# A change to a kernel

A Trainium2 kernel in Tile. Each change is traced through the code before it is run; then its result is given, and at the end why.

## The inputs

From the reference program:

~~~python
D_MODEL = 1024
BATCH = 1
SEQ = 1024
DEPTH = 2
N_MIXERS = 2
N_GDN_LAYERS = (DEPTH + 1) // 2
N_SSD_LAYERS = DEPTH // 2
CONV_K = 4
EPS = 1e-6
GDN_H_QK = 8
GDN_H_V = 16
GDN_DK = 128
GDN_DV = 128
GDN_QK_W = GDN_H_QK * GDN_DK
GDN_V_W = GDN_H_V * GDN_DV
GDN_CONV_C = 2 * GDN_QK_W + GDN_V_W
GDN_IN_W = GDN_CONV_C + GDN_V_W + 2 * GDN_H_V
GDN_CHUNK = 64
SSD_D_INNER = 2 * D_MODEL
SSD_HEADDIM = 64
SSD_H = SSD_D_INNER // SSD_HEADDIM
SSD_N = 128
SSD_G = 8
SSD_R = SSD_H // SSD_G
SSD_CONV_C = SSD_D_INNER + 2 * SSD_G * SSD_N
SSD_IN_W = SSD_D_INNER + SSD_CONV_C + SSD_H
SSD_CHUNK = 128
kernel_name = "hybrid_gdn_mamba2_interleaved"
_first_inputs = setup_inputs
_narrow_inputs = setup_inputs
~~~

The reference program's inputs, by name, type and shape:

~~~text
x: float32 [1, 1024, 1024]
norm_w: float32 [2, 1024]
gdn_w_in: float32 [1, 1024, 6176]
gdn_conv_w: float32 [1, 4, 4096]
gdn_a_log: float32 [1, 16]
gdn_dt_bias: float32 [1, 16]
gdn_norm_w: float32 [1, 128]
gdn_w_out: float32 [1, 2048, 1024]
ssd_w_in: float32 [1, 1024, 6176]
ssd_conv_w: float32 [1, 4, 4096]
ssd_conv_b: float32 [1, 4096]
ssd_dt_bias: float32 [1, 32]
ssd_a_log: float32 [1, 32]
ssd_d: float32 [1, 32]
ssd_norm_w: float32 [1, 2048]
ssd_w_out: float32 [1, 2048, 1024]
final_norm_w: float32 [1024]
~~~

## The kernel

This version passes the check below. Parts that the changes do not touch are left out, as marked.

~~~python
from contextlib import ExitStack
import concourse.bass as bass
import concourse.tile as tile
from concourse import mybir
from concourse._compat import with_exitstack
from concourse.masks import make_identity
F32 = mybir.dt.float32
F32R = mybir.dt.float32r
AF = mybir.ActivationFunctionType
ALU = mybir.AluOpType
AX = mybir.AxisListType
PSUM = bass.MemoryType.PSUM
EPS = 1e-6
P = 128
T = 1024
D = 1024
NT = T // P
KT = D // P
@with_exitstack
def hybrid_trunk(
    ctx: ExitStack,
    tc: tile.TileContext,
# ... lines 23 to 25 left out
):
    nc = tc.nc
    x, out = x[0], out[0]
    gw_in, gw_out = gdn_w_in[0], gdn_w_out[0]
    sw_in, sw_out = ssd_w_in[0], ssd_w_out[0]
    const = ctx.enter_context(tc.tile_pool(name="const", bufs=1))
    apool = ctx.enter_context(tc.tile_pool(name="apool", bufs=2))
    wring = ctx.enter_context(tc.tile_pool(name="wring", bufs=3))
    cv = ctx.enter_context(tc.tile_pool(name="cv", bufs=2))
    st = ctx.enter_context(tc.tile_pool(name="st", bufs=3))
    psum = ctx.enter_context(tc.tile_pool(name="psum", bufs=2, space=PSUM))
    def ps(tag, bufs):
        return psum.tile([P, 512], F32, tag=tag, name=f"ps_{tag}", bufs=bufs)
    ps_proj = lambda: ps("proj", 2)
    ps_pt = lambda: ps("pt", 2)
    ps_tr = lambda: ps("tr", 2)
    ps_sc = lambda: ps("sc", 2)
    ident = const.tile([P, P], F32, tag="ident", name="ident")
    make_identity(nc, ident)
    ones = const.tile([P, P], F32, tag="ones", name="ones")
    nc.gpsimd.memset(ones, 1.0)
    tri = const.tile([P, P], F32, tag="tri", name="tri")
    nc.gpsimd.affine_select(out=tri, in_=ones, pattern=[[1, P]], compare_op=ALU.is_ge,
                            fill=0.0, base=0, channel_multiplier=-1)
    expo = const.tile([P, 16], F32, tag="expo", name="expo")
    nc.gpsimd.memset(expo[:, 0:8], -0.5)
    nc.gpsimd.memset(expo[:, 8:16], 0.5)
    neg_half, pos_half = expo[:, 0:8], expo[:, 8:16]
    def turn_pe(dst, src, eye):
        nc.tensor.transpose(dst, src, eye)
    def load_t(rows, tag):
        n = sum(r.shape[0] for r in rows)
        stage = cv.tile([P, 512], F32, tag="acc", name=f"stage_{tag}", bufs=3)
        o = 0
        for r in rows:
            nc.sync.dma_start(stage[o:o + r.shape[0], 0:P], r)
            o += r.shape[0]
        pt = ps_pt()
        turn_pe(pt[:, 0:n], stage[0:n, 0:P], ident[0:n, 0:n])
        dst = const.tile([P, n], F32, tag=tag, name=tag)
        nc.vector.tensor_copy(dst, pt[:, 0:n])
        return dst
    x1d = [tc.dram_tile([P, D], F32, name=f"x1d{n}") for n in range(NT)]
    def split(hi, lo, src):
        nc.scalar.copy(hi, src)
        nc.vector.tensor_tensor(out=lo, in0=src, in1=hi.bitcast(F32), op=ALU.subtract)
    def load_nw(pool, row):
        t = pool.tile([P, D], F32, tag="nw", name="nw", bufs=1)
        nc.sync.dma_start(t, row.partition_broadcast(P))
        return t
    def rms_rows(pool, xrow, nw):
        xn = pool.tile([P, D], F32, tag="xn", name="xn")
        ss = st.tile([P, 1], F32, tag="ss", name="ss")
        nc.scalar.activation(xn, xrow, AF.Square, accum_out=ss)
        r = st.tile([P, 1], F32, tag="rr", name="rr")
        nc.gpsimd.tensor_scalar(out=r, in0=ss, scalar1=1.0 / D, scalar2=EPS, op0=ALU.mult, op1=ALU.add)
        nc.gpsimd.tensor_tensor(out=r, in0=r, in1=neg_half[:, 0:1], op=ALU.pow)
        nc.vector.scalar_tensor_tensor(out=xn, in0=xrow, scalar=r, in1=nw, op0=ALU.mult, op1=ALU.mult)
        return xn
    def rms_first(sq, xrow, c):
        ss = st.tile([P, 2], F32, tag="ss2", name="ss2", bufs=NT)
        nc.scalar.activation(sq, xrow[:, c * 512:(c + 1) * 512], AF.Square, accum_out=ss[:, 0:1])
        nc.gpsimd.tensor_scalar(out=ss[:, 0:1], in0=ss[:, 0:1], scalar1=1.0 / D, scalar2=EPS, op0=ALU.mult,
                                op1=ALU.add)
        return ss
    def rms_second(xrow, xn, ss, nw, emit, c):
        cs = slice(c * 512, c * 512 + 512)
        nc.scalar.activation(xn[:, cs], xrow[:, cs], AF.Square, accum_out=ss[:, 1:2])
        r = st.tile([P, 1], F32, tag="rr", name="rr")
        nc.gpsimd.tensor_scalar(out=r, in0=ss[:, 1:2], scalar1=1.0 / D, scalar2=ss[:, 0:1], op0=ALU.mult, op1=ALU.add)
        nc.gpsimd.tensor_tensor(out=r, in0=r, in1=neg_half[:, 0:1], op=ALU.pow)
        for kh in range(2):
            cs = slice(kh * 512, kh * 512 + 512)
            nc.vector.scalar_tensor_tensor(out=xn[:, cs], in0=xrow[:, cs], scalar=r, in1=nw[:, cs], op0=ALU.mult,
                                           op1=ALU.mult)
            emit(kh, xn[:, cs])
    def hid_tiles(pool):
        hid = {}
        tg = {"h": ("a0", "a1"), "l": ("a2", "a3")}
        for hl in "hl":
            for kh in range(2):
                for th in range(2):
                    hid[hl, kh, th] = pool.tile([P, 4, 512], F32R, tag=tg[hl][kh],
                                                name=f"hid_{hl}{kh}{th}", bufs=2)
        return hid
    def to_hid(kh, xn, hid, n):
        pt = (ps_tr, ps_sc)[kh]()
        for j in range(4):
            turn_pe(pt[:, j * P:(j + 1) * P], xn[:, j * P:(j + 1) * P], ident)
        th, o = n // 4, (n % 4) * P
        pv = pt.rearrange("p (j t) -> p j t", t=P)
        split(hid["h", kh, th][:, :, o:o + P], hid["l", kh, th][:, :, o:o + P], pv)
    def load_w(w_in, col0, nco):
        res = []
        for kh in range(2):
            raw = wring.tile([P, 4, P], F32, tag="wr", name="wr", bufs=3)
            nc.sync.dma_start(raw[:, :, 0:nco],
                              w_in[kh * 512:(kh + 1) * 512, col0:col0 + nco].rearrange("(k p) c -> p k c", p=P))
            hi = wring.tile([P, 4, P], F32R, tag="wh", name="wh")
            lo = wring.tile([P, 4, P], F32R, tag="wl", name="wl")
            split(hi[:, :, 0:nco], lo[:, :, 0:nco], raw[:, :, 0:nco])
            res.append((hi, lo))
        return res
    def proj_halves(w_in, col0, hid, consume, nco=P):
        w = load_w(w_in, col0, nco)
        def half(th):
            pt = ps_proj()
            due = list(later)
            later.clear()
            for kh in range(2):
                hi, lo = w[kh]
                xh, xl = hid["h", kh, th], hid["l", kh, th]
                for j in range(4):
                    first, last = kh == 0 and j == 0, kh == 1 and j == 3
                    nc.tensor.matmul(pt[0:nco], hi[:, j, 0:nco], xh[:, j, :], start=first, stop=False)
                    nc.tensor.matmul(pt[0:nco], hi[:, j, 0:nco], xl[:, j, :], start=False, stop=False)
                    nc.tensor.matmul(pt[0:nco], lo[:, j, 0:nco], xh[:, j, :], start=False, stop=last)
            for f in due:
                f()
            consume(th, pt)
        for th in range(2):
            yield half(th)
    later = []
    def flush():
        for f in later:
            f()
        later.clear()
    def silu2(dst, src):
        th = cv.tile([P, 512], F32, tag="th", name="th")
        nc.scalar.activation(th, src, AF.Tanh, scale=0.5)
        nc.vector.scalar_tensor_tensor(out=dst, in0=th, scalar=1.0, in1=src, op0=ALU.add, op1=ALU.mult)
    def conv_halves(w_in, col0, hid, cw, ti, bias, emit):
        raws = []
        def consume(th, pt):
            raw = cv.tile([P, 515], F32, tag="raw", name="raw", bufs=3)
# ... lines 161 to 166 left out
            acc = cv.tile([P, 512], F32, tag="acc", name="acc", bufs=3)
# ... lines 168 to 177 left out
    def load_zw(pool, w_in, col0, tags, bufs):
        zh = pool.tile([P, KT, 256], F32R, tag=tags[0], name="zh", bufs=bufs)
        zl = pool.tile([P, KT, 256], F32R, tag=tags[1], name="zl", bufs=bufs)
        for k2 in range(4):
            raw = wring.tile([P, 2, 256], F32, tag="wr", name="wr", bufs=3)
            nc.sync.dma_start(raw, w_in[k2 * 256:(k2 + 1) * 256, col0:col0 + 256].rearrange("(k p) c -> p k c", p=P))
            split(zh[:, 2 * k2:2 * k2 + 2, :], zl[:, 2 * k2:2 * k2 + 2, :], raw)
        return zh, zl
    def z_chunk(pool, hid, zw, n, z=None):
        zh, zl = zw
        pt = ps_proj()[:, 0:256]
        th, o = n // 4, (n % 4) * P
# ... lines 190 to 195 left out
        tz = pool.tile([P, 256], F32, tag="tz", name="tz", bufs=1)
        if z is None:
            z = pool.tile([P, 256], F32, tag="z", name="z", bufs=2)
        nc.scalar.activation(tz, pt, AF.Tanh, scale=0.5)
# ... lines 200 to 215 left out
    def gates(pool, tmp, w_in, col0, hid, nm, nh, a0, finish):
        n = nh * NT
        raw = tmp[:, 0:T]
        wraw = wring.tile([P, KT, 32], F32, tag="wr", name="wraw", bufs=3)
        nc.sync.dma_start(wraw, w_in[:, col0:col0 + 32].rearrange("(k p) c -> p k c", p=P))
        w = wring.tile([P, KT, 64], F32R, tag="wh", name="wg")
        split(w[:, :, 0:32], w[:, :, 32:64], wraw)
        for th in range(2):
# ... lines 224 to 233 left out
        pt = ps_pt()
# ... lines 235 to 241 left out
        def gt(tag):
            return pool.tile([P, nh, NT], F32, tag=tag, name=f"{tag}_{nm}", bufs=1)
# ... lines 244 to 272 left out
    G = {}
    def gc_rows(pool, tag, gcr, h, n4, bufs):
        t = pool.tile([P, 4, P], F32, tag=tag, name="gcrow", bufs=bufs)
        nc.sync.dma_start(t.rearrange("p n c -> p (n c)"), gcr[h, n4 * 512:(n4 + 1) * 512].partition_broadcast(P))
        nc.gpsimd.affine_select(out=t, in_=t, pattern=[[0, 4], [1, P]], compare_op=ALU.is_ge,
                                fill=-1e30, base=0, channel_multiplier=-1)
        return t
    def weight_sums(w_out, nm, which):
        X = lambda c, k: w_out[k * 1024:(k + 1) * 1024, c * 512:(c + 1) * 512]
        parts = {"s1": ((1, 0), (1, 1)), "s2": ((1, 0), (1, 1), (0, 0)), "s3": ((0, 0), (1, 0)),
                 "s4": ((0, 1), (1, 0), (1, 1), (0, 0))}
        forms = {f"x{c}{k}": X(c, k) for c in range(2) for k in range(2)}
        parts = {f: parts[f] for f in which}
        for f in parts:
            forms[f] = tc.dram_tile([1024, 512], F32, name=f"wo_{nm}{f}")
        def steps():
            for q in range(4):
                r = slice(q * 256, (q + 1) * 256)
                for i in range(4):
                    for f, p in parts.items():
                        if i < len(p):
                            src, dst = X(*p[i])[r, :], forms[f][r, :]
                            if i == 0:
                                d = nc.gpsimd.dma_start(dst, src)
                            else:
                                d = nc.gpsimd.dma_start(dst, src, accum_op=ALU.add)
                            tc.keep_in_program_order(d)
                            yield
        return forms, steps()
    def out_proj(yd, X, made, resid):
        tok = lambda t, p: p + 4 * (1 - t)
        sums = {}
        wf = ("x00", "s1", "s2", "x01", "s3", "s4", "x11")
        U = lambda: [ps_proj(), ps_proj(), ps_pt(), ps_pt()]
        V = lambda: [ps_tr(), ps_tr(), ps_sc(), ps_sc()]
        N1, W1 = [], []
        def load_y(k, t, j, tag="acc"):
            yr = cv.tile([P, 515], F32, tag=tag, name="yr", bufs=3)[:, 0:512]
            nc.sync.dma_start(yr, yd[k, 1 - t][j * P:(j + 1) * P, :])
            return yr
# ... lines 313 to 328 left out
        def load_x(f, j):
            raw = wring.tile([P, 512], F32, tag=("wr", "wh", "wl")[ring_at[0] % 3], name="wr", bufs=3)
            ring_at[0] += 1
            nc.sync.dma_start(raw, X[f][j * P:(j + 1) * P, :])
            return raw
        def w_form(f, j):
            if f in X:
                return load_x(f, j)
            add = lambda d, a, b: nc.gpsimd.tensor_tensor(out=d, in0=a, in1=b, op=ALU.add)
            d = W1[j // 4][:, j % 4, :]
            if f == "s1":
                add(d, load_x("x10", j), load_x("x11", j))
            else:
                add(d, d, load_x("x00", j))
            return d
        def pieces(i, j, ring, Tt):
            raw = w_form(wf[i], j)
            wh, wl, yh, yl = ring(j)
            split(wh, wl, raw)
            split(yh, yl, y_form(i, j, Tt))
            return wh, wl, yh, yl
        def mac(pt, pc, p, first, last):
            wh, wl, yh, yl = pc
            c = slice(p * P, (p + 1) * P)
            nc.tensor.matmul(pt, yh[:, c], wh, start=first, stop=False)
            nc.tensor.matmul(pt, yh[:, c], wl, start=False, stop=False)
            nc.tensor.matmul(pt, yl[:, c], wh, start=False, stop=last)
        def product(i, banks, ring, Tt=None):
            for j in range(KT):
                pc = pieces(i, j, ring, Tt)
                for p in range(4):
                    mac(banks[p], pc, p, j == 0, j == KT - 1)
                yield
        def in_a(tags):
            def ring(j):
                a = apool.tile([P, 4, 512], F32R, tag=tags[j % len(tags)], name="wy", bufs=2)
                return [a[:, q, :] for q in range(4)]
            return ring
        M = []
        def early():
            M.extend(apool.tile([P, 4, 512], F32, tag="a0", name="M", bufs=2) for _ in range(2))
            N1.extend(apool.tile([P, 4, 512], F32, tag="a1", name="N1", bufs=2) for _ in range(2))
            if not made:
                W1.extend(apool.tile([P, 4, 512], F32, tag="a3", name="W1", bufs=2) for _ in range(2))
            for i in range(2):
                banks = U()
                yield from product(i, banks, in_a(("a2", "a3") if made else ("a2",)))
                for p in range(4):
                    nc.scalar.copy(M[i][:, p, :], banks[p])
        def rest(npool, nw, on_rows, before_last=lambda: None):
            rows = {t: [npool.tile([P, D], F32, tag="xr", name="xrow", bufs=NT) for _ in range(4)] for t in range(2)}
            Tt = npool.tile([P, 8, 512], F32, tag="T", name="Tt", bufs=1)
            u, m = M
            half = lambda t, p, c: rows[t][p][:, c * 512:(c + 1) * 512]
            def fetch(t, c):
                for p in range(4):
                    tc.keep_in_program_order(nc.sync.dma_start(half(t, p, c),
                                                               resid(tok(t, p))[:, c * 512:(c + 1) * 512]))
            def ring(j):
                return [npool.tile([P, 512], F32R, tag=t, name=t, bufs=4) for t in ("woh", "wol", "yh", "yl")]
            def put(t, p, c, pt, op):
                v = half(t, p, c)
                if op == ALU.add:
                    nc.vector.tensor_tensor(out=v, in0=pt, in1=v, op=ALU.add)
                else:
                    nc.vector.tensor_tensor(out=v, in0=v, in1=pt, op=ALU.subtract)
            def put_u(t, p, c, op, of=u, eng=nc.gpsimd):
                v = half(t, p, c)
                eng.tensor_tensor(out=v, in0=v, in1=of[:, p, :], op=op)
            def grow(p, pt):
                nc.vector.tensor_tensor(out=u[:, p, :], in0=pt, in1=u[:, p, :], op=ALU.add)
            def finish(t, p, c):
                xrow = rows[t][p]
                on_rows(tok(t, p), xrow, lambda emit: rms_second(xrow, npool.tile([P, D], F32, tag="xn", name="xn"),
                                                                 sums[t, p], nw, emit, c))
            def first(t, p, c):
                sums[t, p] = rms_first(npool.tile([P, 512], F32, tag="sq", name="sq", bufs=1), rows[t][p], c)
            def d01():
                for p in range(4):
                    put_u(0, p, 0, ALU.add)
                for p in range(4):
                    put_u(1, p, 1, ALU.subtract, m, nc.vector)
                    put_u(1, p, 0, ALU.add, m)
            def d2(p, pt):
                grow(p, pt)
                put_u(1, p, 0, ALU.add)
            def d3(p, pt):
                put(0, p, 0, pt, ALU.add)
                first(0, p, 0)
            def d4(p, pt):
                grow(p, pt)
                put_u(1, p, 1, ALU.subtract)
                first(1, p, 1)
                put_u(0, p, 1, ALU.subtract)
            def d5(p, pt):
                put(1, p, 0, pt, ALU.add)
                finish(1, p, 0)
            for i, done in ((2, d2), (3, d3), (4, d4), (5, d5)):
                banks = V() if i % 2 else U()
                for j, _ in enumerate(product(i, banks, ring, Tt)):
                    if (i, j) == (2, 1):
                        fetch(0, 0)
                        fetch(1, 1)
                        fetch(1, 0)
                    if (i, j) == (2, 4):
                        d01()
                    if (i, j) == (3, 3):
                        fetch(0, 1)
# ... lines 437 to 441 left out
            for j in range(4):
                pc = pieces(6, j, ring, Tt)
                for p in range(4):
                    mac(banks[p], pc, p, j == 0, False)
            pcs = [pieces(6, j, ring, Tt) for j in range(4, KT)]
            for p in range(4):
                for j in range(4):
                    mac(banks[p], pcs[j], p, False, j == 3)
                put(0, p, 1, banks[p], ALU.subtract)
                finish(0, p, 1)
        return early(), rest
    hid = hid_tiles(apool)
    with tc.tile_pool(name="nrm0", bufs=2) as nrm:
        xrows = []
        for n in range(NT):
            xrow = nrm.tile([P, D], F32, tag="xrow", name="xrow", bufs=NT)
            nc.sync.dma_start(xrow, x[n * P:(n + 1) * P, :])
            xrows.append(xrow)
            if n == 0:
                nw = load_nw(nrm, norm_w[0])
        for n in range(NT):
            xn = rms_rows(nrm, xrows[n], nw)
            for kh in range(2):
                to_hid(kh, xn[:, kh * 512:kh * 512 + 512], hid, n)
    cw_gdn = load_t([gdn_conv_w[0].rearrange("k (t p) -> (k t) p", p=P)], "cw_gdn")
    cw_ssd = load_t([ssd_conv_w[0].rearrange("k (t p) -> (k t) p", p=P)], "cw_ssd")
# ... lines 468 to 471 left out
    gnw_half = const.tile([P, 1], F32, tag="gnw", name="gnw_half")
    nc.vector.tensor_scalar_mul(gnw_half, vecs[:, 48:49], 0.5)
    def bcast(row, n, tag):
        t = const.tile([P, n], F32, tag=tag, name=tag)
        nc.sync.dma_start(t, row.partition_broadcast(P))
        return t
    neg_a = {}
# ... lines 479 to 485 left out
    dskip = bcast(ssd_d[0], 32, "dskip")
    def y_dram(nm):
        return {(k, t): tc.dram_tile([1024, 512], F32, name=f"{nm}{k}{t}") for k in range(2) for t in range(2)}
    def y_cut(yd, g, n):
        return yd[g // 4, n // 4][(g % 4) * 256:(g % 4 + 1) * 256, (n % 4) * P:(n % 4 + 1) * P]
    yd0, yd1 = y_dram("y0d"), y_dram("y1d")
    wo0, steps0 = weight_sums(gw_out, "g", ("s3", "s4"))
    wo1, steps1 = weight_sums(sw_out, "s", ("s1", "s2", "s3", "s4"))
    early0, rest0 = out_proj(yd0, wo0, False, lambda n: x[n * P:(n + 1) * P, :])
    early1, rest1 = out_proj(yd1, wo1, True, lambda n: x1d[n])
    with tc.tile_pool(name="gw", bufs=2) as gw:
        def g_finish(gt, ba, sp, kdec, egc, neggc):
            kd, eg, negc, nbeta = gt("kd"), gt("eg"), gt("negc"), gt("nbeta")
            nc.vector.tensor_copy(kd, kdec)
            nc.vector.tensor_copy(eg, egc)
            nc.vector.tensor_scalar_mul(negc, egc, -1.0)
            nc.scalar.activation(nbeta.rearrange("p h n -> p n h"), ba[:, :, 0:16], AF.Tanh, scale=0.5)
            nc.vector.tensor_scalar(out=nbeta, in0=nbeta, scalar1=-0.5, scalar2=-0.5, op0=ALU.mult, op1=ALU.add)
            return dict(kdec=kd, egc=eg, negc=negc, nbeta=nbeta)
        GS = [dict() for _ in range(8)]
        def l_tile(tag, bufs, rows, hd, n):
            lt = gw.tile([P, P], F32, tag=tag, name="lt", bufs=bufs)
            nc.scalar.activation(lt, rows[:, n % 4, :], AF.Exp, bias=Gg["neggc"][:, hd, n:n + 1])
            return lt
        def k_halves(g):
            kT = GS[g]["kT"] = [gw.tile([P, 512], F32, tag="kT", name="kT", bufs=4) for _ in range(2)]
            yield from conv_halves(gw_in, 1024 + g * P, hid, cw_gdn, 8 + g, None,
                                   lambda th, acc: silu2(kT[th], acc))
        def k_products(g):
            kT = GS[g]["kT"]
            nte = GS[g]["nte"] = gw.tile([P, 16, P], F32, tag="nte", name="nte")
            sk2 = st.tile([P, NT], F32, tag="sk2", name="sk2")
            nbp = st.tile([P, 2, NT], F32, tag="nbp", name="nbp")
            rk = st.tile([P, NT], F32, tag="rk", name="rk")
            for q4 in range(2):
                rows = [gc_rows(gw, "gcr", Gg["gcr"], 2 * g + h, q4, 4) for h in range(2)]
                pk = ps_pt()
                for j in range(4):
                    kc = kT[q4][:, j * P:(j + 1) * P]
                    nc.tensor.matmul(pk[:, j * P:(j + 1) * P], kc, kc, start=True, stop=True)
                ns = slice(q4 * 4, q4 * 4 + 4)
                for j in range(4):
                    n = q4 * 4 + j
                    nc.vector.scalar_tensor_tensor(out=nte[:, n, :], in0=pk[:, j * P:(j + 1) * P], scalar=1.0,
                                                   in1=ident, op0=ALU.mult, op1=ALU.mult, accum_out=sk2[:, n:n + 1])
                nc.vector.tensor_scalar_add(sk2[:, ns], sk2[:, ns], 4.0 * EPS)
                nc.vector.reciprocal(rk[:, ns], sk2[:, ns])
                nc.vector.tensor_tensor(out=nbp[:, :, ns], in0=nbeta[:, 2 * g:2 * g + 2, ns],
                                        in1=rk[:, ns].unsqueeze(1).broadcast_to([P, 2, 4]), op=ALU.mult)
                yield
                for j in range(4):
                    n = q4 * 4 + j
                    for h in range(2):
                        nc.vector.scalar_tensor_tensor(out=nte[:, h * 8 + n, :], in0=pk[:, j * P:(j + 1) * P],
                                                       scalar=nbp[:, h, n:n + 1],
                                                       in1=l_tile("LP", 4, rows[h], 2 * g + h, n),
                                                       op0=ALU.mult, op1=ALU.mult)
                if q4 == 0:
                    yield
            bp = GS[g]["bp"] = st.tile([P, 2, NT], F32, tag="bp", name="bp")
            nc.vector.tensor_scalar_mul(bp, nbp, -1.0)
            skh = GS[g]["skh"] = st.tile([P, NT], F32, tag="skh", name="skh")
            nc.gpsimd.tensor_tensor(out=skh, in0=sk2, in1=pos_half, op=ALU.pow)
            nc.gpsimd.tensor_scalar(out=skh, in0=skh, scalar1=0.5, scalar2=None, op0=ALU.mult)
        def inverse(g):
# ... lines 551 to 556 left out
            X = gw.tile([P, 32, 32], F32, tag="inv4", name="X")
# ... lines 558 to 560 left out
            Dt = gw.tile([P, 16, 32], F32, tag="inv2", name="Dt")
# ... lines 562 to 565 left out
            for s in range(30, -1, -1):
                r0 = (s + 1) // 2
                nr, nj = 16 - r0, 32 - s
                tm = gw.tile([P, 512], F32, tag="inv2", name="tm")
# ... lines 570 to 577 left out
            Ds = gw.tile([P, 16, 64], F32, tag="inv4", name="Ds")
# ... lines 579 to 591 left out
            X1 = gw.tile([P, 16, 32], F32, tag="inv2", name="X1")
# ... lines 593 to 604 left out
            X2 = gw.tile([P, 16, 64], F32, tag="inv4", name="X2")
            def up(px, i):
                nc.tensor.matmul(px[hi_, i % 8, :], nte[lo_, i, hi_], Ds[lo_, i, :], start=True, stop=True)
            def down(pe, i):
                nc.tensor.matmul(pe[lo_, i % 8, :], X2[hi_, i, :], nte[hi_, i, hi_], start=True, stop=True)
# ... lines 610 to 626 left out
        def q_halves(g):
            qT = GS[g]["qT"] = [gw.tile([P, 512], F32, tag="qT", name="qT", bufs=3) for _ in range(2)]
            cq = GS[g]["cq"] = st.tile([P, NT], F32, tag="cq", name="cq")
            def emit(th, acc):
                silu2(qT[th], acc)
                later.append(lambda: stats(th))
            def stats(th):
                pt = ps_pt()
                for j in range(4):
                    turn_pe(pt[:, j * P:(j + 1) * P], qT[th][:, j * P:(j + 1) * P], ident)
                for j in range(4):
                    nc.scalar.activation(pt[:, j * P:(j + 1) * P], pt[:, j * P:(j + 1) * P], AF.Square,
                                         accum_out=cq[:, th * 4 + j:th * 4 + j + 1])
                if th == 1:
                    nc.gpsimd.tensor_scalar(out=cq, in0=cq, scalar1=4.0 * EPS, scalar2=EPS * P,
                                            op0=ALU.add, op1=ALU.mult)
            yield from conv_halves(gw_in, g * P, hid, cw_gdn, g, None, emit)
        def v_halves(g, h):
            vs = GS[g].setdefault("vs", {})
            def emit(th, acc):
                silu2(acc, acc)
                later.append(lambda: turn(th, acc))
            def turn(th, acc):
                vh = vs[h, th] = gw.tile([P, 4, P], F32, tag="vs", name="vs", bufs=6)
                pt = ps_pt()
                for j in range(4):
                    turn_pe(pt[:, j * P:(j + 1) * P], acc[:, j * P:(j + 1) * P], ident)
                for j in range(4):
                    n = th * 4 + j
                    nc.scalar.activation(vh[:, j, :], pt[:, j * P:(j + 1) * P], AF.Copy, scale=GS[g]["skh"][:, n:n + 1])
            yield from conv_halves(gw_in, 2048 + (2 * g + h) * P, hid, cw_gdn, 16 + 2 * g + h, None, emit)
        def z_weights(g):
            GS[g]["zw"] = load_zw(gw, gw_in, 4096 + g * 256, ("zh", "zl"), 1)
        hs = [slice(0, P), slice(P, 2 * P)]
        def scan(g):
            E = GS[g]
# ... lines 663 to 666 left out
            A, C, Z, Y = {}, {}, {}, {}
            def prep(n):
                if n % 4 == 0:
                    for h in range(2):
                        rows[h] = gc_rows(gw, "gcr", Gg["gcr"], hh[h], n // 4, 4)
                kc, qc = cut(kT, n), cut(qT, n)
                pt = ps_tr()
                kt = None
                if n < NT - 1:
                    turn_pe(pt[:, 0:P], kc, ident)
                nc.tensor.matmul(pt[:, P:2 * P], kc, qc, start=True, stop=True)
                if n < NT - 1:
                    kt = gw.tile([P, 256], F32, tag="ktok", name="ktok", bufs=2)
                    for h in range(2):
                        nc.scalar.activation(kt[:, hs[h]], pt[:, 0:P], AF.Copy,
                                             scale=Gg["kdec"][:, hh[h], n:n + 1])
                att = gw.tile([P, 2, P], F32, tag="att", name="att", bufs=3)
                lt = gw.tile([P, 2, P], F32, tag="LS", name="lt", bufs=1)
                for h in range(2):
                    nc.scalar.activation(lt[:, h, :], rows[h][:, n % 4, :], AF.Exp,
                                         bias=Gg["neggc"][:, hh[h], n:n + 1])
                nc.vector.tensor_tensor(out=att, in0=pt[:, P:2 * P].unsqueeze(1).broadcast_to([P, 2, P]), in1=lt,
                                        op=ALU.mult)
                A[n] = kt, att
            def chain(n, S):
# ... lines 692 to 695 left out
                else:
                    pks = pp[:, 256:512]
                    nc.tensor.matmul(pks, cut(kT, n), S, start=True, stop=True)
                    vt = gw.tile([P, 256], F32, tag="vpp", name="vpp", bufs=1)
# ... lines 700 to 706 left out
                p = gw.tile([P, 256], F32, tag="p", name="p", bufs=2)
# ... lines 708 to 715 left out
                Sn = gw.tile([P, 256], F32, tag="S", name="S", bufs=3)
# ... lines 717 to 724 left out
            def output(n):
# ... lines 726 to 734 left out
                o = gw.tile([P, 256], F32, tag="o", name="o", bufs=2)
# ... lines 736 to 742 left out
                so = st.tile([P, 2], F32, tag="so", name="so")
                yn = gw.tile([P, 256], F32, tag="yn", name="yn", bufs=2)
                for h in range(2):
                    nc.scalar.activation(yn[:, hs[h]], o[:, hs[h]], AF.Square, accum_out=so[:, h:h + 1])
                nc.gpsimd.tensor_scalar(out=so, in0=so, scalar1=1.0 / P, scalar2=cq[:, n:n + 1],
                                        op0=ALU.mult, op1=ALU.add)
                nc.gpsimd.tensor_tensor(out=so, in0=so, in1=neg_half[:, 0:2], op=ALU.pow)
                for h in range(2):
                    nc.vector.scalar_tensor_tensor(out=yn[:, hs[h]], in0=o[:, hs[h]], scalar=so[:, h:h + 1],
                                                   in1=z[:, hs[h]], op0=ALU.mult, op1=ALU.mult)
                Y[n] = yn
            def store(n):
                yn = Y.pop(n)
                pt = ps_tr()
                for h in range(2):
                    turn_pe(pt[:, hs[h]], yn[:, hs[h]], ident)
                yg = gw.tile([P, 2, P], F32, tag="yg", name="yg", bufs=1)
                nc.scalar.activation(yg.rearrange("p h t -> p (h t)"), pt[:, 0:256], AF.Copy, scale=gnw_half)
                nc.sync.dma_start(y_cut(yd0, g, n).rearrange("(h p) t -> p h t", p=P), yg)
            S = None
            prep(0)
            if g == 7:
                zt = [gw.tile([P, 2, 256], F32, tag=t, name="z7", bufs=b)
                      for t, b in (("kT", 4), ("kT", 4), ("vs", 6), ("vs", 6))]
            for n in range(NT):
# ... lines 768 to 771 left out
                if n in E.get("Zp", ()):
                    Z[n] = E["Zp"].pop(n)
                elif g < 7:
                    Z[n] = z_chunk(gw, hid, E["zw"], n)
                elif n < 4:
                    for m in (2 * n, 2 * n + 1):
                        Z[m] = z_chunk(gw, hid, E["zw"], m, zt[m // 2][:, m % 2, :])
                with tc.high_priority(60):
                    S = chain(n, S)
# ... lines 781 to 787 left out
        def chain_halves(*its):
            for it in its:
                yield from it
        gates0 = gates(gw, gw.tile([P, 2048], F32, tag="nte", name="gtmp"), gw_in, 6144, hid, "g", 16, 16, g_finish)
# ... lines 792 to 796 left out
        def js_of(g):
            js = []
            if g < 7:
                js = [q_halves(g + 1), v_halves(g + 1, 0), v_halves(g + 1, 1)]
            if g < 6:
                js.append(k_halves(g + 2))
            return chain_halves(*js)
        def once(f, *a):
            f(*a)
            yield
        def early_z():
            Zp = GS[0]["Zp"] = {}
            zt = gw.tile([P, 2, 256], F32, tag="vs", name="z0", bufs=6)
            for n in range(3):
                Zp[n] = z_chunk(gw, hid, GS[0]["zw"], n, zt[:, n, :] if n < 2 else None)
                yield
        J = chain_halves(q_halves(0), v_halves(0, 0), v_halves(0, 1), k_halves(1))
        todo = {"J": J, "P": k_products(0), "I": inverse(0), "Q": k_products(1), "Z": once(z_weights, 0), "K": js_of(0),
                "Y": early_z()}
        for c in "PPPPJJJJJJJ":
            next(todo[c], None)
        with tc.manual_schedule(engines={mybir.EngineType.DVE}):
            for c in "ZIYIYIYIIJQQQII":
                next(todo[c], None)
        for c in "JI":
            for _ in todo[c]:
                pass
        flush()
        for _ in todo["Q"]:
            pass
        for g in range(8):
            J = todo["K"] if g == 0 else js_of(g)
            I = inverse(g + 1) if g < 7 else iter(())
            S = scan(g)
            for slot in range(8):
                if 0 < slot < 4:
                    next(steps0, None)
                if g == 7 and slot > 3:
                    next(early0)
                    next(early0)
                for c in "SIJ":
                    if c == "S":
                        next(S, None)
                        if g == 7 and slot > 3:
                            next(early0)
                    elif c == "I":
                        next(I, None)
                    else:
                        next(J, None)
            for _ in I:
                pass
            flush()
            next(S, None)
            if g < 6:
                for _ in k_products(g + 2):
                    pass
            elif g == 7:
                next(early0)
                next(early0)
            next(S, None)
            if g < 7:
                z_weights(g + 1)
        for _ in early0:
            pass
    hid2 = {}
    with tc.tile_pool(name="nrm1", bufs=2) as nrm:
        nw = load_nw(nrm, norm_w[1])
        def rows_mid(n, xrow, norm):
            nc.sync.dma_start(x1d[n], xrow)
            norm(lambda kh, xn: to_hid(kh, xn, hid2, n))
        rest0(nrm, nw, rows_mid, lambda: hid2.update(hid_tiles(apool)))
    with tc.tile_pool(name="bpool", bufs=2) as bpool, tc.tile_pool(name="sw", bufs=2) as sw:
        def s_finish(gt, ba, sp, kdec, egc, neggc):
            ldt, dtd, egh = gt("ldt"), gt("dtd"), gt("egh")
            nc.vector.tensor_scalar(out=ldt, in0=sp, scalar1=0.25, scalar2=1e-37, op0=ALU.mult, op1=ALU.max)
            nc.scalar.activation(ldt, ldt, AF.Ln)
            nc.vector.tensor_tensor(out=ldt, in0=ldt, in1=neggc, op=ALU.add)
            nc.vector.tensor_tensor(out=dtd, in0=sp, in1=kdec, op=ALU.mult)
            nc.vector.tensor_scalar_mul(egh, egc, 0.5)
            return dict(ldt=ldt, dtd=dtd, egh=egh)
        gs = gates(sw, bpool.tile([P, 2048], F32, tag="a3", name="gtmp", bufs=2), sw_in, 6144, hid2, "s", 32, 0, s_finish)
        GS = [dict() for _ in range(8)]
        v4 = lambda a: a.rearrange("p (h c) -> p h c", c=64)
        def bc_halves(g):
            BC = GS[g]["BC"] = bpool.tile([P, 2, T], F32, tag="a0", name="BC", bufs=2)
            for i, (col, ti) in enumerate(((4096 + g * P, 16 + g), (5120 + g * P, 24 + g))):
                yield from conv_halves(sw_in, col, hid2, cw_ssd, ti, cb_ssd[:, ti:ti + 1],
                                       lambda th, acc, i=i: silu2(BC[:, i, th * 512:(th + 1) * 512], acc))
        def x_halves(g):
            xs = GS[g]["xs"] = bpool.tile([P, NT, 256], F32, tag="a1", name="xs", bufs=2)
            for i in range(2):
                ti = 2 * g + i
                def emit(th, acc, i=i):
                    silu2(acc, acc)
                    later.append(lambda: turn(th, acc, i))
                def turn(th, acc, i):
                    pt = ps_pt()
                    for j in range(4):
                        turn_pe(pt[:, j * P:(j + 1) * P], acc[:, j * P:(j + 1) * P], ident)
                    nc.scalar.activation(xs[:, th * 4:th * 4 + 4, i * P:(i + 1) * P],
                                         pt.rearrange("p (n c) -> p n c", c=P), AF.Copy, scale=0.5)
                yield from conv_halves(sw_in, 2048 + ti * P, hid2, cw_ssd, ti, cb_ssd[:, ti:ti + 1], emit)
        def scan(g):
# ... lines 900 to 903 left out
            def prep(n):
                if n % 4 == 0:
                    for h in range(4):
                        rows[h] = gc_rows(sw, "gcrow", Gs["gcr"], h0 + h, n // 4, 4)
                c = slice(n * P, (n + 1) * P)
                BT, CT, xn_ = BC[:, 0, c], BC[:, 1, c], xs[:, n, :]
                pt = ps_tr()
                nc.tensor.matmul(pt[:, 0:P], BT, CT, start=True, stop=True)
                btok = xw = None
                if n < NT - 1:
                    turn_pe(pt[:, P:2 * P], BT, ident)
                    xw = sw.tile([P, 256], F32, tag="xw", name="xw")
                    nc.gpsimd.tensor_tensor(out=v4(xw), in0=v4(xn_), in1=bc4(dtd, n), op=ALU.mult)
                    btok = sw.tile([P, P], F32, tag="bt", name="bt")
                    nc.scalar.activation(btok, pt[:, P:2 * P], AF.Copy, scale=0.5)
                lt = sw.tile([P, 4, P], F32, tag="L", name="lt")
                for h in range(4):
                    nc.scalar.activation(lt[:, h, :], rows[h][:, n % 4, :], AF.Exp, bias=ldt[:, h0 + h, n:n + 1])
                mts = sw.tile([P, 4, P], F32, tag="M", name="mt")
                nc.vector.tensor_tensor(out=mts, in0=pt[:, 0:P].unsqueeze(1).broadcast_to([P, 4, P]), in1=lt,
                                        op=ALU.mult)
                t2 = sw.tile([P, 256], F32, tag="t2", name="t2")
                nc.gpsimd.tensor_tensor(out=v4(t2), in0=v4(xn_),
                                        in1=dskip[:, h0:h0 + 4].unsqueeze(2).broadcast_to([P, 4, 64]), op=ALU.mult)
                A[n] = btok, xw, mts, t2
            def main(n, S, z):
# ... lines 930 to 933 left out
                if n < NT - 1:
                    pst = ps_sc()
                    nc.tensor.matmul(pst[:, 0:256], btok, xw, start=True, stop=True)
                    S = sw.tile([P, 256], F32, tag="S", name="S")
# ... lines 938 to 950 left out
                y = sw.tile([P, 256], F32, tag="y", name="y")
                nc.vector.tensor_tensor(out=y, in0=py[:, 0:256], in1=t2, op=ALU.add)
                if n > 0:
                    t1 = sw.tile([P, 256], F32, tag="t1", name="t1", bufs=1)
# ... lines 955 to 957 left out
                so = st.tile([P, 2], F32, tag="so", name="so")
                yn = sw.tile([P, 256], F32, tag="yn", name="yn", bufs=2)
# ... lines 960 to 966 left out
            def store(n):
                yn = Y.pop(n)
                pt = ps_tr()
                yg = sw.tile([P, 2, P], F32, tag="yg", name="yg")
                for i in range(2):
                    turn_pe(pt[:, i * P:(i + 1) * P], yn[:, i * P:(i + 1) * P], ident)
                for i in range(2):
                    nc.scalar.activation(yg[:, i, :], pt[:, i * P:(i + 1) * P], AF.Copy,
                                         scale=snw[:, 2 * g + i:2 * g + i + 1])
                nc.sync.dma_start(y_cut(yd1, g, n).rearrange("(h p) t -> p h t", p=P), yg)
            S = None
            Z = {}
            prep(0)
            if g == 7:
                zt = bpool.tile([P, NT, 256], F32, tag="a0", name="z7", bufs=2)
            for n in range(NT):
# ... lines 983 to 991 left out
                S = main(n, S, Z.pop(n))
# ... lines 993 to 999 left out
        for g in range(-1, 8):
            its = [bc_halves(g + 1) if g >= 0 else bc0, x_halves(g + 1)] if g < 7 else []
            J = (y_ for it in its for y_ in it)
            S = scan(g) if g >= 0 else iter(())
            for slot in range(8):
                if g >= 0:
                    next(steps1, None)
                if g == 7 and slot > 3:
                    next(early1)
                    next(early1)
                next(S, None)
                if g == 7 and slot > 3:
                    next(early1)
                next(J, None)
            flush()
            if g == 7:
                next(early1)
                next(early1)
            next(S, None)
            for _ in early1 if g == 7 else ():
                pass
            if g < 7:
                GS[g + 1]["zw"] = load_zw(bpool, sw_in, (g + 1) * 256, ("a2", "a3"), 2)
    with tc.tile_pool(name="nrm2", bufs=2) as nrm:
        nw = load_nw(nrm, final_norm_w)
        def rows_last(n, xrow, norm):
            norm(lambda kh, xn: nc.sync.dma_start(out[n * P:(n + 1) * P, kh * 512:kh * 512 + 512], xn))
        rest1(nrm, nw, rows_last)
_INS = ["x", "norm_w", "gdn_w_in", "gdn_conv_w", "gdn_a_log", "gdn_dt_bias", "gdn_norm_w", "gdn_w_out",
        "ssd_w_in", "ssd_conv_w", "ssd_conv_b", "ssd_dt_bias", "ssd_a_log", "ssd_d", "ssd_norm_w", "ssd_w_out",
        "final_norm_w"]
def kernel(**inputs):
    import numpy as _np
    import concourse.bacc as _bacc
    import concourse.tile as _tile
    from concourse import mybir as _mybir
    from concourse.bass_utils import run_bass_kernel_spmd as _run
    nc = _bacc.Bacc("TRN2", target_bir_lowering=False, num_devices=1)
    arrays, args = {}, []
    for name in _INS:
        a = _np.ascontiguousarray(inputs[name])
        arrays[f"in_{name}_dram"] = a
        args.append(nc.dram_tensor(f"in_{name}_dram", a.shape, _mybir.dt.from_np(a.dtype), kind="ExternalInput").ap())
    args.append(nc.dram_tensor("out_0_dram", (1, T, D), F32, kind="ExternalOutput").ap())
# ... lines 1044 to 1048 left out
~~~

## The check

Each version is built for the chip and then run in the instruction-level simulator with its race detector on. The run must end, and the outputs must be finite and agree with the reference within bounds. A version can fail by a data race, a semaphore race, a deadlock, NaN or inf, wrong values, a read of memory that it has not written, or a refusal by the build. The simulator fills memory that was never written with NaN and refuses most reads of bytes that still belong to an earlier tile. Tile gives a tile its slot at its first write; tiles of one tag take their slots in the order in which the code first writes them, while other ready work may be reordered; a deadlock over slots is found when the kernel is built. The race detector takes semaphore waits and drains, with what follows from them, as order. Queue order serves between TensorE's matmuls and transposes, except in the row-tile case below; on another engine it does not order a compute instruction's write after an earlier compute instruction's read, whatever the distance. It also counts as data races, when nothing orders them, two engines on one PSUM bank and 32-partition quadrant, reads included; two matmuls from different row tiles of one tiling mode into one bank and quadrant; and two Pool instructions in which different Q7 cores both read or both write the same 16 partitions, the cores being counted from each operand's start partition. A wait on an engine's compute instruction covers its earlier compute instructions. Most reads of SBUF or PSUM bytes last written under another tensor's name are refused, padding included.

## Change 1, to the kernel above

~~~diff
--- before.py
+++ after.py
@@ -83,7 +83,7 @@
         nc.vector.scalar_tensor_tensor(out=xn, in0=xrow, scalar=r, in1=nw, op0=ALU.mult, op1=ALU.mult)
         return xn
     def rms_first(sq, xrow, c):
-        ss = st.tile([P, 2], F32, tag="ss2", name="ss2", bufs=NT)
+        ss = st.tile([P, 2], F32, tag="ss8", name="ss8", bufs=NT)
         nc.scalar.activation(sq, xrow[:, c * 512:(c + 1) * 512], AF.Square, accum_out=ss[:, 0:1])
         nc.gpsimd.tensor_scalar(out=ss[:, 0:1], in0=ss[:, 0:1], scalar1=1.0 / D, scalar2=EPS, op0=ALU.mult,
                                 op1=ALU.add)
@@ -91,6 +91,23 @@
     def rms_second(xrow, xn, ss, nw, emit, c):
         cs = slice(c * 512, c * 512 + 512)
         nc.scalar.activation(xn[:, cs], xrow[:, cs], AF.Square, accum_out=ss[:, 1:2])
+        r = st.tile([P, 1], F32, tag="rr", name="rr")
+        nc.gpsimd.tensor_scalar(out=r, in0=ss[:, 1:2], scalar1=1.0 / D, scalar2=ss[:, 0:1], op0=ALU.mult, op1=ALU.add)
+        nc.gpsimd.tensor_tensor(out=r, in0=r, in1=neg_half[:, 0:1], op=ALU.pow)
+        for kh in range(2):
+            cs = slice(kh * 512, kh * 512 + 512)
+            nc.vector.scalar_tensor_tensor(out=xn[:, cs], in0=xrow[:, cs], scalar=r, in1=nw[:, cs], op0=ALU.mult,
+                                           op1=ALU.mult)
+            emit(kh, xn[:, cs])
+    def rms_first0(pool, xrow):
+        xn = pool.tile([P, D], F32, tag="xn", name="xn")
+        ss = st.tile([P, 2], F32, tag="ss2", name="ss2")
+        nc.scalar.activation(xn[:, 0:512], xrow[:, 0:512], AF.Square, accum_out=ss[:, 0:1])
+        nc.gpsimd.tensor_scalar(out=ss[:, 0:1], in0=ss[:, 0:1], scalar1=1.0 / D, scalar2=EPS, op0=ALU.mult,
+                                op1=ALU.add)
+        return xn, ss
+    def rms_second0(xrow, xn, ss, nw, emit):
+        nc.scalar.activation(xn[:, 512:1024], xrow[:, 512:1024], AF.Square, accum_out=ss[:, 1:2])
         r = st.tile([P, 1], F32, tag="rr", name="rr")
         nc.gpsimd.tensor_scalar(out=r, in0=ss[:, 1:2], scalar1=1.0 / D, scalar2=ss[:, 0:1], op0=ALU.mult, op1=ALU.add)
         nc.gpsimd.tensor_tensor(out=r, in0=r, in1=neg_half[:, 0:1], op=ALU.pow)
@@ -109,7 +126,7 @@
                                                 name=f"hid_{hl}{kh}{th}", bufs=2)
         return hid
     def to_hid(kh, xn, hid, n):
-        pt = (ps_tr, ps_sc)[kh]()
+        pt = (ps_pt, ps_sc)[kh]()
         for j in range(4):
             turn_pe(pt[:, j * P:(j + 1) * P], xn[:, j * P:(j + 1) * P], ident)
         th, o = n // 4, (n % 4) * P
@@ -380,10 +397,8 @@
             Tt = npool.tile([P, 8, 512], F32, tag="T", name="Tt", bufs=1)
             u, m = M
             half = lambda t, p, c: rows[t][p][:, c * 512:(c + 1) * 512]
-            def fetch(t, c):
-                for p in range(4):
-                    tc.keep_in_program_order(nc.sync.dma_start(half(t, p, c),
-                                                               resid(tok(t, p))[:, c * 512:(c + 1) * 512]))
+            def fetch(t, p, c):
+                tc.keep_in_program_order(nc.sync.dma_start(half(t, p, c), resid(tok(t, p))[:, c * 512:(c + 1) * 512]))
             def ring(j):
                 return [npool.tile([P, 512], F32R, tag=t, name=t, bufs=4) for t in ("woh", "wol", "yh", "yl")]
             def put(t, p, c, pt, op):
@@ -426,14 +441,13 @@
             for i, done in ((2, d2), (3, d3), (4, d4), (5, d5)):
                 banks = V() if i % 2 else U()
                 for j, _ in enumerate(product(i, banks, ring, Tt)):
-                    if (i, j) == (2, 1):
-                        fetch(0, 0)
-                        fetch(1, 1)
-                        fetch(1, 0)
-                    if (i, j) == (2, 4):
+                    if i == 2 and j < 6:
+                        for q in range(2 * j, 2 * j + 2):
+                            fetch(*((0, q, 0), (1, q - 4, 1), (1, q - 8, 0))[q // 4])
+                    if (i, j) == (2, 6):
                         d01()
-                    if (i, j) == (3, 3):
-                        fetch(0, 1)
+                    if i == 3 and j < 4:
+                        fetch(0, j, 1)
                 if i == 5:
                     before_last()
                 for p in range(4):
@@ -450,6 +464,45 @@
                 put(0, p, 1, banks[p], ALU.subtract)
                 finish(0, p, 1)
         return early(), rest
+    def out_rows(yd, w_out, resid, wpools, npool, nw, on_rows, keep):
+        def load_kq(nh, kq):
+            hi = wpools[nh].tile([P, 4, 512], F32R, tag=("a0", "a0", "a1", "a1")[kq], name="woh", bufs=2)
+            lo = wpools[nh].tile([P, 4, 512], F32R, tag=("a2", "a2", "a3", "a3")[kq], name="wol", bufs=2)
+            for j in range(4):
+                k = kq * 4 + j
+                raw = wring.tile([P, 512], F32, tag="wr", name="wr", bufs=3)
+                nc.sync.dma_start(raw, w_out[k * P:(k + 1) * P, nh * 512:(nh + 1) * 512])
+                split(hi[:, j, :], lo[:, j, :], raw)
+            return hi, lo
+        w = {(0, kq): load_kq(0, kq) for kq in range(4)}
+        for nh in range(2):
+            for n in range(NT):
+                if nh == 0 and n >= 4:
+                    w[1, n - 4] = load_kq(1, n - 4)
+                pt = ps_proj()
+                for kq in range(4):
+                    yr = cv.tile([P, 4, P], F32, tag="acc", name="yr", bufs=3)
+                    nc.sync.dma_start(yr, yd[n][kq * 512:(kq + 1) * 512, :].rearrange("(k p) t -> p k t", p=P))
+                    yh = wring.tile([P, 4, P], F32R, tag="wh", name="yh")
+                    yl = wring.tile([P, 4, P], F32R, tag="wl", name="yl")
+                    split(yh, yl, yr)
+                    hi, lo = w[nh, kq]
+                    for j in range(4):
+                        first, last = kq == 0 and j == 0, kq == 3 and j == 3
+                        nc.tensor.matmul(pt, yh[:, j, :], hi[:, j, :], start=first, stop=False)
+                        nc.tensor.matmul(pt, yh[:, j, :], lo[:, j, :], start=False, stop=False)
+                        nc.tensor.matmul(pt, yl[:, j, :], hi[:, j, :], start=False, stop=last)
+                xin = cv.tile([P, 512], F32, tag="th", name="xin")
+                nc.sync.dma_start(xin, resid(n)[:, nh * 512:(nh + 1) * 512])
+                if nh == 0:
+                    nc.vector.tensor_tensor(out=xin, in0=pt, in1=xin, op=ALU.add)
+                    nc.sync.dma_start(keep[n][:, 0:512], xin)
+                else:
+                    xrow = npool.tile([P, D], F32, tag="xr", name="xrow")
+                    nc.sync.dma_start(xrow[:, 0:512], keep[n][:, 0:512])
+                    xn, ss = rms_first0(npool, xrow)
+                    nc.vector.tensor_tensor(out=xrow[:, 512:1024], in0=pt, in1=xin, op=ALU.add)
+                    on_rows(n, xrow, lambda emit: rms_second0(xrow, xn, ss, nw, emit))
     hid = hid_tiles(apool)
     with tc.tile_pool(name="nrm0", bufs=2) as nrm:
         xrows = []
@@ -488,10 +541,9 @@
         return {(k, t): tc.dram_tile([1024, 512], F32, name=f"{nm}{k}{t}") for k in range(2) for t in range(2)}
     def y_cut(yd, g, n):
         return yd[g // 4, n // 4][(g % 4) * 256:(g % 4 + 1) * 256, (n % 4) * P:(n % 4 + 1) * P]
-    yd0, yd1 = y_dram("y0d"), y_dram("y1d")
-    wo0, steps0 = weight_sums(gw_out, "g", ("s3", "s4"))
+    yd0 = [tc.dram_tile([2048, P], F32, name=f"y0d{n}") for n in range(NT)]
+    yd1 = y_dram("y1d")
     wo1, steps1 = weight_sums(sw_out, "s", ("s1", "s2", "s3", "s4"))
-    early0, rest0 = out_proj(yd0, wo0, False, lambda n: x[n * P:(n + 1) * P, :])
     early1, rest1 = out_proj(yd1, wo1, True, lambda n: x1d[n])
     with tc.tile_pool(name="gw", bufs=2) as gw:
         def g_finish(gt, ba, sp, kdec, egc, neggc):
@@ -758,7 +810,7 @@
                     turn_pe(pt[:, hs[h]], yn[:, hs[h]], ident)
                 yg = gw.tile([P, 2, P], F32, tag="yg", name="yg", bufs=1)
                 nc.scalar.activation(yg.rearrange("p h t -> p (h t)"), pt[:, 0:256], AF.Copy, scale=gnw_half)
-                nc.sync.dma_start(y_cut(yd0, g, n).rearrange("(h p) t -> p h t", p=P), yg)
+                nc.sync.dma_start(yd0[n][g * 256:(g + 1) * 256, :].rearrange("(h p) t -> p h t", p=P), yg)
             S = None
             prep(0)
             if g == 7:
@@ -829,16 +881,9 @@
             I = inverse(g + 1) if g < 7 else iter(())
             S = scan(g)
             for slot in range(8):
-                if 0 < slot < 4:
-                    next(steps0, None)
-                if g == 7 and slot > 3:
-                    next(early0)
-                    next(early0)
                 for c in "SIJ":
                     if c == "S":
                         next(S, None)
-                        if g == 7 and slot > 3:
-                            next(early0)
                     elif c == "I":
                         next(I, None)
                     else:
@@ -850,22 +895,19 @@
             if g < 6:
                 for _ in k_products(g + 2):
                     pass
-            elif g == 7:
-                next(early0)
-                next(early0)
             next(S, None)
             if g < 7:
                 z_weights(g + 1)
-        for _ in early0:
-            pass
-    hid2 = {}
+    bctx = ExitStack()
+    bpool = bctx.enter_context(tc.tile_pool(name="bpool", bufs=2))
+    hid2 = hid_tiles(apool)
     with tc.tile_pool(name="nrm1", bufs=2) as nrm:
         nw = load_nw(nrm, norm_w[1])
         def rows_mid(n, xrow, norm):
-            nc.sync.dma_start(x1d[n], xrow)
+            nc.sync.dma_start(x1d[n][:, 512:1024], xrow[:, 512:1024])
             norm(lambda kh, xn: to_hid(kh, xn, hid2, n))
-        rest0(nrm, nw, rows_mid, lambda: hid2.update(hid_tiles(apool)))
-    with tc.tile_pool(name="bpool", bufs=2) as bpool, tc.tile_pool(name="sw", bufs=2) as sw:
+        out_rows(yd0, gw_out, lambda n: x[n * P:(n + 1) * P, :], (apool, bpool), nrm, nw, rows_mid, x1d)
+    with tc.tile_pool(name="sw", bufs=2) as sw:
         def s_finish(gt, ba, sp, kdec, egc, neggc):
             ldt, dtd, egh = gt("ldt"), gt("dtd"), gt("egh")
             nc.vector.tensor_scalar(out=ldt, in0=sp, scalar1=0.25, scalar2=1e-37, op0=ALU.mult, op1=ALU.max)
@@ -1020,6 +1062,7 @@
                 pass
             if g < 7:
                 GS[g + 1]["zw"] = load_zw(bpool, sw_in, (g + 1) * 256, ("a2", "a3"), 2)
+    bctx.close()
     with tc.tile_pool(name="nrm2", bufs=2) as nrm:
         nw = load_nw(nrm, final_norm_w)
         def rows_last(n, xrow, norm):
~~~

### Trace

1. The hunks in order.
 - `rms_first`: tag `ss2` becomes `ss8`, still `bufs=NT`.
 - `rms_second` is restated; new `rms_first0` and `rms_second0` use tags `xn`, `ss2` (st default 3) and `rr`.
 - `to_hid`: the kh=0 bank moves from `tr` to `pt`.
 - `fetch` takes one `p`; its calls spread over i=2, j=0..5 and i=3, j=0..3; `d01` moves to (2,6).
 - New `out_rows`: apool and bpool tags a0..a3, wring `wr`/`wh`/`wl`, cv `acc`/`th`, PSUM `proj`, nrm `xr`/`xn`.
 - `yd0` becomes eight [2048,128] DRAM tiles; `wo0`, `steps0`, `early0`, `rest0` go.
 - `store` of the first scan writes the new `yd0`.
 - The group loop loses its `steps0` and `early0` calls.
 - `bpool` opens earlier, through `bctx`; `hid2` is created up front; `out_rows` replaces `rest0`; `bctx.close()` comes after the second scan.

2. Norm helpers. `rms_first0` writes xn[:,0:512] by Square with the sum in ss[:,0:1], and Pool turns that into sum/D+EPS. `rms_second0` squares columns 512:1024 into ss[:,1:2], and Pool forms ss1/D + ss0, then pow -0.5. The result is rsqrt of the mean square plus EPS, with EPS added once. Both ss columns are written before they are read. The DVE then overwrites both halves of xn, and Tile tracks that write after the ACT write. Operands for Pool are all in SBUF. The ring `ss2` has three slots and one row uses one at a time, so nothing waits backwards.

3. `to_hid` on `pt`. PSUM tags remain proj 2, pt 2, tr 2, sc 2, eight banks. In the first norm phase `pt` and `sc` are otherwise idle; `load_t` takes `pt` afterwards. In the middle phase `out_rows` uses only `proj`. Each `pt` tile is filled by four transposes, then read by `split`, then freed, so the ring turns over.

4. Does the spread of `fetch` leave a half-row unread by DMA when it is first used? At i=2, j=0 gives q=0,1: (0,0,0),(0,1,0). j=2 gives q=4,5: (1,0,1),(1,1,1). j=5 gives q=10,11: (1,2,0),(1,3,0). The tuple index q//4 is at most 2. All twelve are issued by j=5, and `d01` at j=6 touches exactly rows[0] c=0, rows[1] c=1 and rows[1] c=0. At i=3, j=0..3 bring (0,p,1), first used in `d4` after i=4. The `xr` tag has eight slots for eight rows, so no fetch waits on a later release. Every half has its writer in time.

5. `yd0` indexing. `store` for group g writes rows g*256 to g*256+255 of yd0[n], head h and channel p at g*256+h*128+p. `out_rows` reads rows kq*512..kq*512+511 as "(k p) t -> p k t", so slice j is row block k=kq*4+j. The weight block is w_out[k*128:(k+1)*128]. For g=7, rows 1792..2047 land in kq=3, j=2,3. All 2048 rows are written before `out_rows` begins in the code, and the tiles are `dram_tile`s, whose dependences Tile tracks. The old `y_cut` had the same channel order, so the contraction matches.

6. The product. yh[:,j,:] is [128 channels, 128 tokens] stationary, hi[:,j,:] is [128,512] moving, and the output [128,512] fp32 is 2 KiB, one bank. Forty-eight matmuls go into one bank: start only at kq=0, j=0 on the first, stop on the last. The three terms hi·hi, hi·lo, lo·hi follow the other projections. The Trainium skill says that the first matmul of a group clears the bits over its bank and the rest accumulate; one group owns the bank, so no other group's clear intervenes. DVE then reads one PSUM operand and one SBUF operand, within its one-PSUM-input limit.

7. Do the slots of apool deadlock, since `hid_tiles(apool)` is called before the weights ask for theirs? Slots are given at first write. Writers by tag a0: the old hid h00 and h01, then w[0,0] and w[0,1], then hid2 h00 at nh=1, n=0, then hid2 h01 at n=4. The old hid is last read by the z projections of group 7, which `zt` completes by n<4, all earlier in the code. w[0,*] is last read at nh=0, n=7, before any hid2 write. Tags a1, a2, a3 repeat this with kq 2,3 and the lo parts. No release depends on a later first write.

8. bpool likewise. w[1,0..3] are loaded at nh=0, n=4..7: a0 gets kq 0,1; a1 kq 2,3; a2 and a3 the lo parts; two slots each. They are last read at nh=1, n=7. `gtmp` (a3), BC (a0), xs (a1) and zw (a2, a3) are written after. Keys (1,0)..(1,3) exist before nh=1 starts.

9. Small rings. `wr` holds one raw until its split; `wh`/`wl` have three slots for yh/yl, freed by their twelve matmuls. `acc` slots are 2060 bytes wide at least and yr is 2048 bytes, all of it written by the DMA. `th` has two slots for xin, freed after the store (nh=0) or the add (nh=1). None is held across a wait for its own tag.

10. Who writes each half of x1d? At nh=0, columns 0:512 come from xin by `keep[n][:, 0:512]`. At nh=1, xrow[:,0:512] is read back from there, and the add fills xrow[:,512:1024]. The store of x1d columns 512:1024 comes next. Two DMAs on one queue are not ordered by that queue, as the Trainium skill states, so the readback needs a semaphore; x1d is a Tile DRAM tile, and Tile emits the wait for this read after write. Both halves exist before the last projection fetches them.

11. Pool nesting and space. gw closes, bpool opens, nrm1 opens and closes, sw opens and closes, bpool closes: last in, first out. The middle phase holds bpool 64 KiB plus nrm1 of nw 4, xr 8, xn 8: 84 KiB. Before it was nrm1 alone with xr 32, T 16, rings 32, xn 8, sq 2, nw 4: 94 KiB. `st` grows by three small padded slots, 96 bytes, also present in the gw phase. That phase's full total cannot be formed because the tiles of `gates` are partly left out; growth is small.

12. Removed calls. `early0` wrote M, N1 and W1 in apool and `steps0` wrote DRAM sums; both had readers only in `rest0`, which is gone. The S generator is still advanced eight times in slots and twice after, so the scan's progress is unchanged. `rest`'s default `before_last` covers `rest1`. Some lines of `scan` and `rest` are left out; no verdict rests on them.

13. Engine legality. New Pool instructions touch only ss, r and neg_half, all in SBUF; DMAs touch only SBUF and DRAM; F32R tiles are written by ACT copy and DVE subtract as elsewhere. Lambdas over xrow, xn and ss are called in the same trip, so late binding does no harm.

14. Weighing. No step reached a fault. The riskiest new access is the reuse of apool slots by hid2 after w[0,*]; it closes on `to_hid` running only under `nh == 1`, after the last read of w[0,*]. Second is the x1d readback, closed by Tile's dependence on the DRAM tile. A residual doubt is the 96 bytes in the gw phase. The forecast is a pass.

Verdict before the run: it passes the check (chance of passing: 85 in 100).

### Result

The version passed the check. It also gave the right result on a Trainium2 chip.

## Why change 1 passed

A near version was refused by the build:

~~~text
ValueError: Not enough space for pool "nrm2" with 94 kb per partition, max_allocated=0 in MemoryType.SB. There was 40.96875 kb per partition left
  Pool allocated at kernel.py:1064
  line 1086, in kernel: hybrid_trunk(tc, *args)
~~~

From that version to this one:

~~~diff
--- before.py
+++ after.py
@@ -899,5 +899,6 @@
             if g < 7:
                 z_weights(g + 1)
-    bpool = ctx.enter_context(tc.tile_pool(name="bpool", bufs=2))
+    bctx = ExitStack()
+    bpool = bctx.enter_context(tc.tile_pool(name="bpool", bufs=2))
     hid2 = hid_tiles(apool)
     with tc.tile_pool(name="nrm1", bufs=2) as nrm:
@@ -1062,4 +1063,5 @@
             if g < 7:
                 GS[g + 1]["zw"] = load_zw(bpool, sw_in, (g + 1) * 256, ("a2", "a3"), 2)
+    bctx.close()
     with tc.tile_pool(name="nrm2", bufs=2) as nrm:
         nw = load_nw(nrm, final_norm_w)
~~~

The place where this change could most easily break is SBUF space after the second scan. `bpool` now opens before `nrm1`, because `out_rows` puts its second weight half there through `(apool, bpool)`, so it can no longer share the `with` line of `sw`. It must still be gone when `nrm2` opens, since `rest1` needs the large pool there: `xr` 32 KiB, `T` 16, the four rings 32, `xn` 8, `nw` 4 and `sq` 2, which is 94 KiB.

The near version entered `bpool` in `ctx`, which holds it to the end of the kernel. The build then refused "nrm2" with 94 kb wanted and 40.96875 kb left. `bpool` has tags a0 to a3, two bufs of 8 KiB each, 64 KiB; giving that back leaves 104.96875 kb, enough for 94. `bctx.close()` before the `nrm2` line does exactly this, and `sw` is closed by then, so the order is last in, first out. The rule comes from the message: a pool must fit in what the open pools leave.

The data paths hold too. Each half of `x1d` is written before `fetch` reads it, and `hid2` is first written only under nh == 1, after the last read of `w[0, kq]`.

The trace in hindsight. Step 11 decided it: it saw "bpool closes" after `sw` and the nesting order, though it named neither `nrm2` nor its 94 KiB and summed only the middle phase.

Step 11's sums stand: 64 + 4 + 8 + 8 is 84, and three new `ss2` slots padded to 32 bytes per partition are 96 bytes. Step 12 is false in "both had readers only in `rest0`": `early0` itself read W1, when `pieces` split the `s1` form that `w_form` had put there. That reader went with `early0`, so the conclusion stands.

Step 9's "`acc` slots are 2060 bytes wide at least" agrees with 515 fp32.

The pass settles the doubt about space in the gw phase and the slot order in apool.

To carry over. When a change opens a pool earlier so that a new phase can use it, check where it closes and add up the largest pool opened after that point against what is left.
